# A change to a kernel

A Trainium2 kernel in Tile. Each change is traced through the code before it is run; then its result is given, and at the end why.

## The inputs

From the reference program:

~~~python
D_MODEL = 1024
BATCH = 1
SEQ = 512
DEPTH = 1
CTX_LEN = 256
GRID_W = 64
EPS = 1e-6
CHUNK = 128
A_GROUPS = 8
A_WIDTH = 1024
A_GROUP_DIM = A_WIDTH // A_GROUPS
N_HEADS = 16
N_KV_HEADS = 4
HEAD_DIM = 64
B_WIDTH = N_HEADS * HEAD_DIM
KV_WIDTH = N_KV_HEADS * HEAD_DIM
WINDOW = 128
BLOCK = 128
ROPE_BASE = 10000.0
N_EXPERTS = 16
CAPACITY_FACTOR = 2
D_EXPERT = 2048
OFF_U = 0
OFF_VA = OFF_U + A_WIDTH
OFF_Q = OFF_VA + A_WIDTH
OFF_K = OFF_Q + B_WIDTH
OFF_VB = OFF_K + KV_WIDTH
OFF_GATE = OFF_VB + KV_WIDTH
IN_COLS = OFF_GATE + 2 * D_MODEL
kernel_name = "hybrid_gmlp_window_gqa_ec_moe_dit"
_drawn_inputs = setup_inputs
def setup_inputs(seed: int = 0) -> dict:
    key = jax.random.key(seed)
    ks = jax.random.split(key, 24)
    f32 = jnp.float32
    D = D_MODEL
    def nrm(k, shape, s):
        return jax.random.normal(k, shape, f32) * s
    return {
        "x": nrm(ks[0], (BATCH, SEQ, D), 1.0),
        "c": nrm(ks[1], (BATCH, D), 1.0),
        "ctx": nrm(ks[2], (BATCH, CTX_LEN, D), 1.0),
        "c_ctx": nrm(ks[3], (D,), 1.0),
        "w_ada": nrm(ks[4], (DEPTH, D, 6 * D), 0.3 * D ** -0.5),
        "b_ada": nrm(ks[5], (DEPTH, 6 * D), 0.02),
        "norm1_g": 1.0 + nrm(ks[6], (DEPTH, D), 0.05),
        "w_in": nrm(ks[7], (DEPTH, D, IN_COLS), D ** -0.5),
        "b_merge_gate": nrm(ks[8], (DEPTH, 2 * D), 0.02),
        "gmlp_ln_g": 1.0 + nrm(ks[9], (DEPTH, A_WIDTH), 0.05),
        "gmlp_ln_b": nrm(ks[10], (DEPTH, A_WIDTH), 0.02),
        "w_spatial": nrm(ks[11], (DEPTH, A_GROUPS, CHUNK, CHUNK), CHUNK ** -0.5),
        "b_spatial": nrm(ks[12], (DEPTH, A_GROUPS, CHUNK), 0.02),
        "attn_sink": nrm(ks[13], (DEPTH, N_HEADS), 0.5),
        "w_proj_a": nrm(ks[14], (DEPTH, A_WIDTH, D), A_WIDTH ** -0.5),
        "w_proj_b": nrm(ks[15], (DEPTH, B_WIDTH, D), B_WIDTH ** -0.5),
        "w_out": nrm(ks[16], (DEPTH, D, D), D ** -0.5),
        "norm2_g": 1.0 + nrm(ks[17], (DEPTH, D), 0.05),
        "w_router": nrm(ks[18], (DEPTH, D, N_EXPERTS), D ** -0.5),
        "w_exp_gate": nrm(ks[19], (DEPTH, N_EXPERTS, D, D_EXPERT), D ** -0.5),
        "w_exp_up": nrm(ks[20], (DEPTH, N_EXPERTS, D, D_EXPERT), D ** -0.5),
        "w_exp_down": nrm(ks[21], (DEPTH, N_EXPERTS, D_EXPERT, D), D_EXPERT ** -0.5),
        "final_g": 1.0 + nrm(ks[22], (D,), 0.05),
    }
def setup_inputs(seed=0):
    import zlib
    import numpy as np
    out = dict(_drawn_inputs(seed))
    spreads = {}
    factors = {'ctx': 8.0,
     'c_ctx': 6.148,
     'b_ada': 5.619,
     'norm1_g': 8.0,
     'b_merge_gate': 8.0,
     'gmlp_ln_g': 8.0,
     'gmlp_ln_b': 8.0,
     'b_spatial': 8.0,
     'attn_sink': 8.0,
     'w_proj_b': 3.535,
     'norm2_g': 8.0}
    for name, (base, spread) in spreads.items():
        noise = np.random.default_rng([zlib.crc32(name.encode()), seed]).standard_normal(out[name].shape)
        drawn = base * np.exp(spread * noise) if base else spread * noise
        out[name] = __import__('jax').numpy.asarray(drawn.astype(out[name].dtype))
    for name, factor in factors.items():
        out[name] = (out[name] * factor).astype(out[name].dtype)
    return out
~~~

## The kernel

This version passes the check below. Parts that the changes do not touch are left out, as marked.

~~~python
import numpy as np
import concourse.bass as bass
import concourse.tile as tile
from concourse import mybir
F32 = mybir.dt.float32
F32R = mybir.dt.float32r
AF = mybir.ActivationFunctionType
ALU = mybir.AluOpType
AX = mybir.AxisListType
PSUM = bass.MemoryType.PSUM
P = 128
D = 1024
T = 512
NT = 4
CT = 2
KD = 8
H = 16
G = 4
DH = 64
E = 16
CAP = 64
DE = 2048
EPS = 1e-6
NEG = -1e30
NS = 26
KEEP = 24
PARTS = (0, 9, 11, 15, 24)
SLOTS = (
# ... lines 29 to 37 left out
TAB_MASK = 0
TAB_C = 1152
TAB_S = 1408
TAB_IOTA = 1664
TAB_ID = 1728
TAB_N = 1856
C_BADA = 0
C_N1 = 16
C_C = 24
C_CCTX = 32
C_BG = 40
C_N2 = 56
C_LG = 64
C_LB = 72
C_FG = 80
C_N = 88
C_FIRST = 40
def shape_tables():
# ... lines 56 to 71 left out
    iota = np.tile(np.arange(1, CAP + 1, dtype=np.float32), (P, 1))
    return np.concatenate([mask.reshape(P, -1), cos.reshape(P, -1), sin.reshape(P, -1),
                           iota, np.eye(P, dtype=np.float32)], axis=1).astype(np.float32)
def bc_rows(ap1d, n):
    return bass.AP(tensor=ap1d.tensor, offset=ap1d.offset, ap=[[0, P], [1, n]])
def layer(tc, I, out, dbg=None):
# ... lines 78 to 80 left out
    with ExitStack() as st:
        cp = st.enter_context(tc.tile_pool(name="cp", bufs=1))
        sm = st.enter_context(tc.tile_pool(name="sm", bufs=6))
        tiny = st.enter_context(tc.tile_pool(name="tiny", bufs=12))
        psb = st.enter_context(tc.tile_pool(name="psb", bufs=4, space=PSUM))
        ps2 = st.enter_context(tc.tile_pool(name="ps2", bufs=2, space=PSUM))
        st.enter_context(tc.manual_schedule())
        homes = iter(SLOTS)
        slots = ExitStack()
        slot_pools = {i: (slots if i < KEEP else st).enter_context(tc.tile_pool(name=f"slot{i}", bufs=1))
                      for i in (*range(KEEP, NS), *range(KEEP))}
        def W(dt=F32):
            return slot_pools[next(homes)].tile([P, 2048], dt, name="w")
        def S(dt=F32):
            return sm.tile([P, 512], dt, name="s")
        def V(n=4):
            t = tiny.tile([P, 16], F32, name="v")
            return t[:, :n]
        def B(dt=F32):
            return psb.tile([P, 512], dt, name="b")
        def B2():
            return ps2.tile([P, 1024], F32, name="b2")
        def split(hi, lo, raw, eng=dve):
            act.activation(hi, raw, AF.Copy)
            eng.tensor_tensor(lo, raw, hi.bitcast(F32), ALU.subtract)
        def mm3(o, sh, sl, mh, ml, first, last):
            pe.matmul(o, sh, mh, start=first, stop=False)
            pe.matmul(o, sh, ml, start=False, stop=False)
            pe.matmul(o, sl, mh, start=False, stop=last)
        tab = W()
        tab2 = cp.tile([P, TAB_N - TAB_IOTA], F32, name="tab2")
# ... lines 112 to 117 left out
        idr = cp.tile([P, P], F32R, name="idr")
        dve.tensor_copy(idr, idt)
        mhalf = cp.tile([P, 1], F32, name="mhalf")
# ... lines 121 to 123 left out
        silu_c = cp.tile([P, KD], F32, name="silu_c")
        vT = cp.tile([P, C_N], F32, name="vT")
        modT = cp.tile([P, 16, 2], F32, name="modT")
        sink = cp.tile([P, H], F32, name="sink")
# ... lines 128 to 149 left out
        def load(i):
            if i >= len(chunks) or i in raws:
                return
            r = W()
# ... lines 154 to 167 left out
        def prep(i, piece=None):
            if i >= len(chunks) or i in split_done and i not in partial:
                return
            load(i)
            by_row = lambda w: w.rearrange("p (k c) -> p k c", c=512 if i < 2 or i >= 30 else 256)
            if i not in split_done:
                split_done[i] = (by_row(W(F32R)), by_row(W(F32R)))
                partial[i] = 0
            hi, lo = split_done[i]
            k0 = partial[i]
            k1 = hi.shape[1] if piece is None else k0 + hi.shape[1] // 4
            split(hi[:, k0:k1], lo[:, k0:k1], by_row(raws[i])[:, k0:k1], dve if piece is None else gp)
            partial[i] = k1
            if k1 == hi.shape[1]:
                del partial[i]
        partial = {}
        tiles = {}
        def prep_tile(i):
            c, f = divmod(i, 2)
            if c >= 30 or i in tiles:
                return
            load(c)
            hl_ = W(F32R)
            rv = raws[c].rearrange("p (k c) -> p k c", k=KD)[:, :, f * P:(f + 1) * P]
            hi, lo = [hl_[:, x * D:(x + 1) * D].rearrange("p (k c) -> p k c", k=KD) for x in range(2)]
            split(hi, lo, rv)
            tiles[i] = (hi, lo)
        xs = [W(), W()]
# ... lines 196 to 204 left out
        def load_ada(h):
            for i in range(4):
                w = W()
                for j in range(2):
                    k = 2 * i + j
                    wv = w[:, j * D:(j + 1) * D].rearrange("p (m c) -> p m c", m=2)
                    src = I["w_ada"][0, k * P:(k + 1) * P, 0:2048].rearrange("p (m a c) -> a p m c", m=2, a=2)[h]
                    sp.dma_start(wv, src)
                ada[h, i] = w
# ... lines 214 to 221 left out
        sp.dma_start(rows2[C_LB - C_FIRST:C_LB - C_FIRST + 8, :], I["gmlp_ln_b"][0].rearrange("(r p) -> r p", p=P))
        sp.dma_start(rows2[C_FG - C_FIRST:C_FG - C_FIRST + 8, :], I["final_g"].rearrange("(r p) -> r p", p=P))
        def rstd_of(ss, n):
            m = V(1)
            dve.tensor_scalar(m, ss, 1.0 / n, EPS, ALU.mult, ALU.add)
            r = V(1)
            gp.tensor_tensor(r, m, mhalf, ALU.pow)
            return r
        def sum_sq(xt):
            scr = B2()
            ss = V(1)
            act.activation(scr, xt, AF.Square, accum_out=ss)
            return ss
        def scale_rows(xt, ss):
            r = rstd_of(ss, D)
            dve.tensor_scalar(xt, xt, r, None, ALU.mult)
# ... lines 238 to 244 left out
        def mod_rows(h, i):
            if i == 0:
                pms[h] = b2m[:, :512] if h else B()
            for m in range(2):
                for j in range(2):
                    o = 32 * (2 * j + m)
                    pe.matmul(pms[h][o:o + 32, :], sT[:, 2 * i + j, :], ada[h, i][:, j * D + m * 512:j * D + (m + 1) * 512],
                              start=(i == 0), stop=(i == 3))
        def mod_cols(h, fill=lambda: None):
# ... lines 254 to 261 left out
            mv = modT.rearrange("p (m q) c -> p m q c", m=2)[:, :, 4 * h:4 * h + 4]
            bv = vT[:, C_BADA:C_BADA + 16].rearrange("p (m q) -> p m q", m=2)[:, :, 4 * h:4 * h + 4]
            for c in range(2):
                dve.tensor_tensor(mv[:, :, :, c], ptv[:, 0, :, :, c], bv, ALU.add)
                dve.tensor_tensor(mv[:, :, :, c], ptv[:, 1, :, :, c], mv[:, :, :, c], ALU.add)
            for c in range(2):
                dve.scalar_tensor_tensor(mv[:, 1, :, c], mv[:, 1, :, c], 1.0,
                                         vT[:, C_N1 + 4 * h:C_N1 + 4 * h + 4], ALU.add, ALU.mult)
        def mod_x(h, preps=0):
            for k in range(4 * h, 4 * h + 5):
                if k < 4 * h + 4:
                    dve.tensor_scalar(hr(k), hr(k), modT[:, 8 + k, 0:1], modT[:, k, 0:1], ALU.mult, ALU.add)
                    act.activation(hh(k), hr(k), AF.Copy)
                    if k % 4 < preps:
                        prep(0, 0)
                if k > 4 * h:
                    dve.tensor_tensor(hl(k - 1), hr(k - 1), hh(k - 1).bitcast(F32), ALU.subtract)
        cr, chi, clo = W(), W(F32R), W(F32R)
        def mod_ctx(h):
            for k in range(4 * h, 4 * h + 4):
                c = slice(k * 256, (k + 1) * 256)
                dve.tensor_scalar(cr[:, c], cr[:, c], modT[:, 8 + k, 1:2], modT[:, k, 1:2], ALU.mult, ALU.add)
            c = slice(h * D, (h + 1) * D)
            split(chi[:, c], clo[:, c], cr[:, c])
        K2 = [W(F32R) for _ in range(3)]
        Vs = W()
        vv = Vs[:, :6 * 256].rearrange("p (t g d) -> p t g d", t=6, g=G)
        def rope(o, src, t, nh, eng=dve):
# ... lines 290 to 297 left out
            for b in range(2):
                sb_ = sinT[:, t, :, b, :][:, None].to_broadcast([P, nh, 2, 16])
                dve.tensor_tensor(tv[:, :, :, b, :], sv[:, :, :, 1 - b, :], sb_, ALU.mult)
            eng.tensor_tensor(o, o, tmp[:, :n], ALU.add)
        KS = {}
        def stack_keys(kt, src):
            kh, kl = S(F32R), S(F32R)
            KS[kt] = (kh, kl)
            khv = kh[:, :512].rearrange("p (g x d) -> p g x d", g=G, x=2)
            klv = kl[:, :512].rearrange("p (g x d) -> p g x d", g=G, x=2)
            sb_ = src.rearrange("p (g d) -> p g d", g=G)[:, :, None, :].to_broadcast([P, G, 2, DH])
            act.activation(khv, sb_, AF.Copy, scale=0.125)
            for x in range(2):
                dve.scalar_tensor_tensor(klv[:, :, x, :], src.rearrange("p (g d) -> p g d", g=G), 0.125,
                                         khv[:, :, x, :].bitcast(F32), ALU.mult, ALU.subtract)
        def turn_keys(kt):
            for x, kk in enumerate(KS.pop(kt)):
                p = B(F32R)
                for g in range(G):
                    pe.transpose(p[:, g * P:(g + 1) * P], kk[:, g * P:(g + 1) * P], idr)
                if kt < 2:
                    d = K2[2].rearrange("p (x g j q) -> p x g j q", x=2, g=G, j=2)[:, x, :, kt, :]
                else:
                    d = K2[x].rearrange("p (g j q) -> p g j q", g=G, j=NT)[:, :, kt - 2, :]
                act.activation(d, p.bitcast(F32).rearrange("p (g q) -> p g q", g=G), AF.Copy)
        def turn_rows():
            p = B2()
            n = C_N - C_FIRST
            pe.transpose(p[:, :n], rows2, idt[:n, :n])
            dve.tensor_copy(vT[:, C_FIRST:], p[:, :n])
        def turn_ctx():
            for i in range(4):
                p = B2()[:, :512]
                for j in range(2):
                    for t in range(CT):
                        k = 2 * i + j
                        pe.transpose(p[:, (2 * j + t) * P:(2 * j + t + 1) * P],
                                     xc[:, t * D + k * P:t * D + (k + 1) * P], idt)
                if i % 2:
                    act.activation(cr[:, i * 512:(i + 1) * 512], p, AF.Copy)
                else:
                    dve.tensor_copy(cr[:, i * 512:(i + 1) * 512], p)
# ... lines 340 to 344 left out
        for t in range(NT + 1):
            if t < NT:
                x_r[t] = rstd_of(x_ss[t], D)
            if t == NT - 1:
                dve.tensor_copy(vT[:, :C_FIRST], pv[:, :C_FIRST])
            if t:
                dve.tensor_scalar(xt_(t - 1), xt_(t - 1), x_r[t - 1], None, ALU.mult)
        act.activation(silu_c, vT[:, C_C:C_C + 8], AF.Silu)
        act.activation(sT[:, :, 0:1], silu_c[:, :, None], AF.Copy)
        act.activation(sT[:, :, 1:2], vT[:, C_CCTX:C_CCTX + 8, None], AF.Silu)
        for k in range(KD):
            p = B()
# ... lines 357 to 378 left out
        def project(kt, k):
            wh, wl = split_done[k // 4]
            if kt < 2:
                c0 = k * 256 + kt * P
                a, b = chi[:, c0:c0 + P], clo[:, c0:c0 + P]
            else:
                a, b = hh(k)[:, (kt - 2) * P:(kt - 1) * P], hl(k)[:, (kt - 2) * P:(kt - 1) * P]
            mm3(kp(kt), a, b, wh[:, k % 4, :], wl[:, k % 4, :], k == 0, k == KD - 1)
# ... lines 387 to 402 left out
        todo = [0, 1, 2, 3]
        mod_cols(1, lambda: [project(0, todo.pop(0)) for _ in range(2)])
        mod_x(1)
        kps[1] = B2()
# ... lines 407 to 412 left out
        def key_tile(kt):
            act.activation(vv[:, kt], kp(kt)[:, 256:].rearrange("p (g d) -> p g d", g=G), AF.Copy)
            if kt < 2:
                stack_keys(kt, kp(kt)[:, :256])
            else:
                kr = S()
                rope(kr[:, :256], kp(kt)[:, :256], kt - 2, G)
                stack_keys(kt, kr[:, :256])
# ... lines 421 to 428 left out
        QT = {}
        def project_tiles(ci, evict, ahead):
            for t in range(NT):
                wh, wl = split_done[ci]
                p = B()
                for k in range(KD):
                    mm3(p[:, :256], hh(k)[:, t * P:(t + 1) * P], hl(k)[:, t * P:(t + 1) * P],
                        wh[:, k, :], wl[:, k, :], k == 0, k == KD - 1)
                    if k % 2:
                        if stages:
                            stages.pop(0)()
                        if k == 1:
                            ahead(t)
# ... lines 442 to 456 left out
                def parts():
                    act.activation(q2v[:, :, 0, :], qrv, AF.Copy)
                    eng.tensor_tensor(q2v[:, :, 1, :], qrv, q2v[:, :, 0, :].bitcast(F32), ALU.subtract)
                def turn():
                    pt_ = B(F32R)
                    for h in range(4):
                        pe.transpose(pt_[:, h * P:(h + 1) * P], q2[:, h * P:(h + 1) * P], idr)
                    act.activation(qv[:, :, t * P:(t + 1) * P],
                                   pt_.bitcast(F32).rearrange("p (h t) -> p h t", h=4), AF.Copy)
                return [lambda: rope(qr[:, :256], p[:, :256], t, 4, eng), parts, lambda: None, turn]
            return project_tiles(ci, evict, lambda t: prep(ci + 1, t))
        VA = []
# ... lines 469 to 472 left out
            def evict(t, p):
                d = VA[t // 2][:, (t % 2) * D + c * 256:(t % 2) * D + (c + 1) * 256]
                return [lambda: act.activation(d, p[:, :256], AF.Copy)]
            def ahead(t):
                if c < 3:
                    prep(ci + 1, t)
                elif t in (0, 2):
                    prep_tile(20 + t // 2)
            return project_tiles(ci, evict, ahead)
        yb = []
        SMX = {}
        lg_slots = [W() for _ in range(3)]
        lg_bufs = [lg_slots[i // 3][:, (i % 3) * 644:(i % 3 + 1) * 644] for i in range(8)]
        def attn_scores(g, n):
# ... lines 487 to 492 left out
            for r in range(4):
# ... lines 494 to 504 left out
                dve.tensor_tensor_reduce(s[:, :w_], p[:, 256:256 + w_], mask[:, c0:c0 + w_],
                                         -1.0, sk, ALU.add, ALU.min, mx[:, r:r + 1])
                sm_t.append(s)
                yield
        def attn_exp(g, n):
            sm_t, mx, kts = SMX[g, n]
            w_ = len(kts) * P + 1
            den = V(4)
            SMX[g, n] += (den,)
            for r in range(4):
                act.activation(sm_t[r][:, :w_], sm_t[r][:, :w_], AF.Exp, bias=mx[:, r:r + 1], scale=-1.0,
                               accum_out=den[:, r:r + 1])
                yield
        def attn_norm(g, n):
            sm_t, mx, kts, den = SMX[g, n]
            w_ = len(kts) * P
            for r in range(4):
                if r % 2 == 0:
                    rd = V(2)
                    dve.reciprocal(rd, den[:, r:r + 2])
                if r == 3:
                    act.activation(sm_t[r][:, :w_], sm_t[r][:, :w_], AF.Copy, scale=rd[:, 1:2])
                else:
                    dve.tensor_scalar(sm_t[r][:, :w_], sm_t[r][:, :w_], rd[:, r % 2:r % 2 + 1], None, ALU.mult)
                yield
        def attn_out(g, blk):
            sm_t, mx, kts, den = SMX.pop((g, blk))
            if g % 2 == 0 and blk == 0:
                yb.append(W())
            y = B()
            ss = {}
            def weigh(j):
                s = ss.pop(j)
                for h in range(2):
                    pe.matmul(y[h * 64:(h + 1) * 64, :256], vv[:, kts[j], g, :], s[:, h * 256:(h + 1) * 256],
                              start=(j == 0), stop=(j == len(kts) - 1))
# ... lines 541 to 559 left out
        def filler():
            for g in range(1, G):
                yield from q_chunk(g)
            for c in range(4):
                yield from va_chunk(c)
# ... lines 565 to 597 left out
        while stages:
            stages.pop(0)()
        wsp, wst = W(), None
        wsr = wsp[:, :D].rearrange("p (g q) -> p g q", g=8)
# ... lines 602 to 613 left out
        def fold_bias():
            for a in range(2):
                p = B()
                pe.matmul(p, ones, wsT[:, a * 4:a * 4 + 4, :], start=True, stop=True)
                for g in range(a * 4, a * 4 + 4):
                    dve.scalar_tensor_tensor(bsp[:, g, :], p[:, g % 4 * P:(g % 4 + 1) * P], vT[:, C_LB + g:C_LB + g + 1],
                                             bsp[:, g, :], ALU.mult, ALU.add)
        va = lambda t: VA[t // 2][:, (t % 2) * D:(t % 2 + 1) * D]
        def ln_tile(t):
            act.activation(va(t), va(t), AF.Gelu_apprx_tanh)
            bs = V(12)
            for a in range(2):
                dve.bn_stats(bs[:, a * 6:a * 6 + 6], va(t)[:, a * 512:(a + 1) * 512])
            mv = V(2)
            dve.bn_aggr(mv, bs)
            m, r = V(1), V(1)
            dve.tensor_scalar(m, mv[:, 1:2], EPS, None, ALU.add)
            gp.tensor_tensor(r, m, mhalf, ALU.pow)
            dve.tensor_scalar(va(t), va(t), mv[:, 0:1], r, ALU.subtract, ALU.mult)
        ya_hi, ya_lo = [W(F32R), W(F32R)], [W(F32R), W(F32R)]
        us = {}
        def u_tile(g):
            wh, wl = tiles[20 + g]
            p = B()
            for k in range(KD):
                mm3(p, wh[:, k], wl[:, k], hh(k), hl(k), k == 0, k == KD - 1)
            prep_tile(22 + g)
            load((22 + g) // 2 + 1)
            us[g] = S()
            act.activation(us[g][:, :512], p, AF.Gelu_apprx_tanh)
        def mix_tile(g):
            u = us.pop(g)
            pmx = B()
            for n in range(NT):
                pe.matmul(pmx[:, n * P:(n + 1) * P], va(n)[:, g * P:(g + 1) * P], wsT[:, g, :], start=True, stop=True)
            tmp = S()
            dve.scalar_tensor_tensor(tmp[:, :512].rearrange("p (n q) -> p n q", n=NT),
                                     pmx.rearrange("p (n q) -> p n q", n=NT), vT[:, C_LG + g:C_LG + g + 1],
                                     bsp[:, g, None, :].to_broadcast([P, NT, P]), ALU.mult, ALU.add)
            dve.tensor_tensor(u[:, :512], u[:, :512], tmp[:, :512], ALU.mult)
            split(ya_hi[g // 4][:, (g % 4) * T:(g % 4 + 1) * T], ya_lo[g // 4][:, (g % 4) * T:(g % 4 + 1) * T],
                  u[:, :512])
        ln_tile(0)
# ... lines 657 to 668 left out
        sh2c, a2c, g2c = [cp.tile([P, KD], F32, name=n) for n in ("sh2c", "a2c", "g2c")]
        macc = {}
        a2x, sh2x, n2x = vT[:, 0:KD], vT[:, KD:2 * KD], vT[:, 3 * KD:4 * KD]
        sp.dma_start(n2x.rearrange("p (h j) -> p h j", h=2), I["norm2_g"][0].rearrange("(h p j) -> p h j", h=2, j=4))
        adas = {}
        def mod_load(i):
            if i >= 16:
                return
            h, k = divmod(i, KD)
            if k == 0:
                macc[h] = W()
                gp.memset(macc[h], 0.0)
                sp.dma_start(macc[h][0:1, :], I["b_ada"][0:1, 2048 + h * 2048:4096 + h * 2048])
            adas[i] = W()
            sp.dma_start(adas[i], I["w_ada"][0, k * P:(k + 1) * P, 2048 + h * 2048:4096 + h * 2048])
        def mod_step(i):
            h, k = divmod(i, KD)
            w = adas.pop(i)
            for a in range(2):
                c = slice(a * D, (a + 1) * D)
                dve.scalar_tensor_tensor(macc[h][:, c], w[:, c], silu_c[:, k:k + 1], macc[h][:, c], ALU.mult, ALU.add)
        msum = {}
        def mod_sum(h):
# ... lines 692 to 694 left out
            if h == 0:
                for a in range(2):
                    p = B()
                    c = slice(a * 512, (a + 1) * 512)
                    pe.matmul(p, ones, m[:, c], start=True, stop=True)
                    dve.tensor_copy(g1b[:, c], p)
            p = B()
            for j in range(4):
                pe.matmul(p[32 * j:32 * j + 32, :], ones[:, :32], m[:, j * 512:(j + 1) * 512], start=True, stop=True)
            msum[h] = S()
            dve.tensor_copy(msum[h], p)
        def mod_turn(h):
            by_4 = lambda v: v.rearrange("p (j q) -> p j q", q=4)
            def turned(cols):
                p = B()
                for q in range(4):
                    pe.transpose(p[:, q * P:(q + 1) * P], msum[h][:, cols(q)], idt)
                return p.rearrange("p (q j c) -> p j q c", q=4, j=4)[:, :, :, 0]
            pv = turned(lambda q: slice(q * P, (q + 1) * P))
            px = turned(lambda q: slice(q, 512, 4))
            if h == 0:
                dve.tensor_copy(by_4(sh2c), pv[:, 2:])
                dve.tensor_copy(by_4(sh2x), px[:, 2:])
            else:
                dve.scalar_tensor_tensor(by_4(a2x), px[:, :2], 1.0, by_4(n2x), ALU.add, ALU.mult)
                dve.scalar_tensor_tensor(by_4(a2c), pv[:, :2], 1.0, by_4(vT[:, C_N2:C_N2 + KD]), ALU.add, ALU.mult)
                dve.tensor_copy(by_4(g2c), pv[:, 2:])
                wt = S()[:, :KD * E].rearrange("p (k e) -> p k e", k=KD)
                dve.tensor_tensor(wt, wr, sh2c[:, :, None].to_broadcast([P, KD, E]), ALU.mult)
                dve.tensor_tensor(wr, wr, a2c[:, :, None].to_broadcast([P, KD, E]), ALU.mult)
                dve.tensor_reduce(part, wt.rearrange("p k e -> p e k"), axis=AX.X, op=ALU.add)
        pos = cp.tile([P, NT, E], F32, name="pos")
        part = pos[:, 1]
        def shift_logits():
            ones = S()[:, :P]
            gp.memset(ones, 1.0)
            p = B()
            pe.matmul(p[:, :E], ones, part, start=True, stop=True)
            dve.tensor_copy(lc, p[:, :E])
        mA = [W(), W()]
# ... lines 735 to 739 left out
        wr = cp.tile([P, KD, E], F32, name="wr")
        lc = cp.tile([P, E], F32, name="lc")
        sp.dma_start(wr, I["w_router"][0].rearrange("(k p) e -> p k e", p=P))
        mod_load(0)
        for side in range(2):
            yh, yl = (yah, yal) if side == 0 else (ybh, ybl)
            for c in range(4):
                i0 = 28 + side * 16 + 4 * c
                if side == 1 and c % 2 == 0:
                    mg_hi.append(W(F32R))
                    mg_lo.append(W(F32R))
                zs = []
                for u_ in range(4):
                    f = 2 * c + u_ % 2
                    wh, wl = tiles[i0 + u_]
                    p = B()
                    ah, al = (hh, hl) if u_ < 2 else (yh, yl)
                    for k in range(KD):
                        mm3(p, wh[:, k], wl[:, k], ah(k), al(k), k == 0, k == KD - 1)
                    prep_tile(i0 + u_ + 2)
                    load((i0 + u_ + 2) // 2 + 1)
                    if side == 0:
                        mod_load(c * 4 + u_ + 1)
                    if side == 1 and c == 0 and u_ == 0:
                        yb_hi, yb_lo = [W(F32R), W(F32R)], [W(F32R), W(F32R)]
                        for i in range(2):
                            split(yb_hi[i], yb_lo[i], yb[i])
                    if u_ < 2:
                        z = S()
                        zs.append(z)
                        act.activation(z, p, AF.Sigmoid, bias=vT[:, C_BG + side * 8 + f:C_BG + side * 8 + f + 1])
                    else:
                        z = zs[u_ - 2]
# ... lines 773 to 775 left out
                        else:
                            dve.tensor_tensor(z, p, z, ALU.mult)
                            dve.tensor_tensor(z, m, z, ALU.add)
                            split(mg_hi[f // 4][:, (f % 4) * T:(f % 4 + 1) * T],
                                  mg_lo[f // 4][:, (f % 4) * T:(f % 4 + 1) * T], z)
                    if side == 0:
# ... lines 782 to 786 left out
                    if (side, c, u_) == (1, 2, 1):
                        shift_logits()
                    if side == 1 and c == 3 and u_ in (1, 2):
                        for q in range(4):
                            prep(29 + u_, q)
# ... lines 792 to 798 left out
        NP = E * 24
        GATE, ROWS = 15, 0
# ... lines 801 to 805 left out
        def slot(i, n=1):
            a = max(p for p in PARTS if p <= i)
            return parts[a][:, (i - a) * 2048:(i - a + n) * 2048]
        def longest(t):
            if t < KEEP:
                return 4
            if t < 48 or t >= NP - 4:
                return 1
            return 2 if t < 96 or t >= NP - 8 else 4
        runs = []
        t, before = 0, {}
        for src, m in blocks:
            a = 0
            while a < m:
                n = 1
                while a + n < m and n < longest(t) and home[t + n] == home[t] + n and home[t + n] not in PARTS:
                    n += 1
                need = max(before.get(home[t + x], -1) for x in range(n)) + 1
# ... lines 824 to 829 left out
        def load_runs(wanted):
            while coming and wanted(coming[0]):
                t, n, src, _ = coming.pop()
                sp.dma_start(slot(home[t], n), src)
                coming.extend([r for r in [next(runs, None)] if r])
        def open_ring():
            slots.close()
            for a, b in zip(PARTS, PARTS[1:]):
                pool = st.enter_context(tc.tile_pool(name=f"part{a}", bufs=1, reuse_waits="tile"))
                parts[a] = pool.tile([P, (b - a) * 2048], F32, name="part")
            load_runs(lambda r: r[0] < KEEP)
        mgh = lambda k: mg_hi[k // 4][:, (k % 4) * T:(k % 4 + 1) * T]
        mgl = lambda k: mg_lo[k // 4][:, (k % 4) * T:(k % 4 + 1) * T]
        acc = [W(), W()]
        xacc = lambda t: acc[t // 2][:, (t % 2) * D:(t % 2 + 1) * D]
        for t in range(NT):
            sp.dma_start(xacc(t), I["x"][0, t * P:(t + 1) * P, :])
        load(32)
        load(33)
        xnw = []
        xn = lambda t: xnw[t // 2][:, (t % 2) * D:(t % 2 + 1) * D]
        rstd2 = cp.tile([P, NT], F32, name="rstd2")
        aff = cp.tile([P, NT, E], F32, name="aff")
        def out_cols(t, c0, n, hooks):
            p = B()[:, :n]
            for k in range(KD):
                wh, wl = split_done[30 + c0 // 512 * 2 + k // 4]
                c = slice(c0 % 512, c0 % 512 + n)
                mm3(p, mgh(k)[:, t * P:(t + 1) * P], mgl(k)[:, t * P:(t + 1) * P], wh[:, k % 4, c], wl[:, k % 4, c],
                    k == 0, k == KD - 1)
                if k + 1 in hooks:
                    hooks[k + 1]()
            return p
        def add_cols(t, c0, n, p):
            c = slice(c0, c0 + n)
            u = S()[:, :n]
            dve.tensor_tensor(u, p, g1b[:, c], ALU.mult)
            dve.tensor_tensor(xacc(t)[:, c], xacc(t)[:, c], u, ALU.add)
            scr = S()
            s1 = V(1)
            act.activation(scr[:, :n], xacc(t)[:, c], AF.Square, accum_out=s1)
            return s1
        def add_squares(t, c0, n, s1):
            m = V(1)
            if t in MS:
                dve.scalar_tensor_tensor(m, s1, 1.0 / D, MS[t], ALU.mult, ALU.add)
            else:
                dve.tensor_scalar(m, s1, 1.0 / D, EPS, ALU.mult, ALU.add)
            MS[t] = m
            if c0 + n == D:
                gp.tensor_tensor(rstd2[:, t:t + 1], m, mhalf, ALU.pow)
        MS = {}
        XT = {}
        lgb = [B2(), B2()]
        lg = lambda t: lgb[t // 2][:, (t % 2) * 512:(t % 2) * 512 + E]
        def turn_cols(t, c0, n, eng):
            p = B()
            for k in range(n // P):
                pe.transpose(p[:, k * P:(k + 1) * P], xacc(t)[:, c0 + k * P:c0 + (k + 1) * P], idt)
            XT[t, c0] = S()
            if eng is act:
                act.activation(XT[t, c0][:, :n], p[:, :n], AF.Copy)
            else:
                dve.tensor_copy(XT[t, c0][:, :n], p[:, :n])
        strips = {}
        fold = pos[:, 0]
        dve.tensor_reduce(fold, idt.rearrange("p (j c) -> p c j", j=4)[:, :E], axis=AX.X, op=ALU.add)
        def logit_cols(t, c0, n):
            x = XT.pop((t, c0))
            if n == 512:
                p = B()
                w = wr.rearrange("p k e -> p (k e)")
                for k in range(4):
                    pe.matmul(p[32 * k:32 * k + 32, :P], w[:, k * E:k * E + 32], x[:, k * P:(k + 1) * P],
                              start=True, stop=True)
                dve.tensor_copy(x[:, :P], p[:, :P])
                strips[t] = x
                return
            for i in range(n // P):
                k = c0 // P + i
                pe.matmul(lg(t), x[:, i * P:(i + 1) * P], wr[:, k, :], start=False, stop=(k == KD - 1))
        def add_strips(t):
            pe.matmul(lg(t), strips.pop(t)[:, :P], fold, start=True, stop=False)
        cur = [S(), S()]
        def soft_exp(t):
            l = V(E)
            dve.scalar_tensor_tensor(l, lg(t), rstd2[:, t:t + 1], lc, ALU.mult, ALU.add)
            nm = V(1)
            dve.tensor_reduce(nm, l, axis=AX.X, op=ALU.max, negate=True)
            ex, sm_ = V(E), V(1)
            act.activation(ex, l, AF.Exp, bias=nm, accum_out=sm_)
            return ex, sm_
        def soft_end(t, ex, sm_):
            rs = V(1)
            dve.reciprocal(rs, sm_)
            dve.tensor_scalar(aff[:, t, :], ex, rs, None, ALU.mult)
        def turn_aff(ts):
            p = B()
            for t in ts:
                pe.transpose(p[:E, t * P:(t + 1) * P], aff[:, t, :], idt)
            c = slice(ts[0] * P, (ts[-1] + 1) * P)
            if len(ts) > 1:
                act.activation(cur[0][:E, c], p[:E, c], AF.Copy)
            else:
                dve.tensor_copy(cur[0][:E, c], p[:E, c])
        def keep_warm(after, n=3):
            w = B()
            pe.matmul(w[:8, :8], after[:E, :8], one_t[:, :8], start=True, stop=True)
            w = B()
            for _ in range(n):
                pe.matmul(w, idr, idr[:, None, :].to_broadcast([P, 4, P]), start=True, stop=True)
        one_t = S()[:E]
        gp.memset(one_t, 1.0)
        act.activation(V(1), mhalf, AF.Exp)
        units = [(t, c0, n) for c0, n in ((0, 512), (512, 256), (768, 256)) for t in range(NT)]
        for i, (t, c0, n) in enumerate(units):
            before = units[i - 1] if i else None
            hooks = {4: lambda: turn_cols(*before, act), 7: lambda: logit_cols(*before)} if i else {}
            if strips:
                hooks[3] = lambda: add_strips(units[i - 2][0])
            p = out_cols(t, c0, n, hooks)
            soft = soft_exp(t - 1) if c0 == 768 and t else None
            s1 = add_cols(t, c0, n, p)
            if soft:
                soft_end(t - 1, *soft)
            add_squares(t, c0, n, s1)
            if i < 2:
                for q in range(4):
                    prep(32 + i // 1, q)
        turn_cols(*units[-1], dve)
        turn_aff([0, 1, 2])
        logit_cols(*units[-1])
        soft_end(3, *soft_exp(3))
        turn_aff([3])
        open_ring()
        for i in range(CAP // 8):
            m8 = V(8)
            a, b = cur[i % 2], cur[1 - i % 2]
            dve.max(m8[:E], a[:E, :T])
            dve.match_replace(b[:E, :T], m8[:E], a[:E, :T], -1.0)
            if i > 2:
                keep_warm(m8)
        sel, cs = S(), S()
        dve.tensor_scalar(sel[:E, :T], cur[0][:E, :T], 0.0, None, ALU.is_lt)
        keep_warm(sel, 4)
        pp = [B(), B()]
        for a in range(2):
            c = slice(a * 256, (a + 1) * 256)
            dve.tensor_tensor_scan(cs[:E, c], one_t[:, c], sel[:E, c], cs[:E, 255:256] if a else 0.0, ALU.mult, ALU.add)
            if a == 0:
                keep_warm(cs, 2)
            dve.tensor_tensor(sel[:E, c], cs[:E, c], sel[:E, c], ALU.mult)
            for t in (2 * a, 2 * a + 1):
                pe.transpose(pp[a][:, t % 2 * E:(t % 2 + 1) * E], sel[:E, t * P:(t + 1) * P], idt[:E, :E])
        for a in range(2):
            act.activation(pos[:, 2 * a:2 * a + 2], pp[a][:, :2 * E].rearrange("p (t e) -> p t e", t=2), AF.Copy)
        XE = {}
        def one_hot(e, scale=None):
            oh = S()[:, :512].rearrange("p (t s) -> p t s", t=NT)
            for t in range(NT):
                o = oh[:, t].rearrange("p (h s) -> p h s", h=2)
                if scale is None:
                    dve.tensor_scalar(o, iota, pos[:, t, e:e + 1], None, ALU.is_equal)
                else:
                    dve.tensor_scalar(o, iota, pos[:, t, e:e + 1], scale[:, t:t + 1], ALU.is_equal, ALU.mult)
            return oh
        def to_modulated(e, p, ks, c0=0):
            for k in ks:
                j, h = k % 4, k // 4
                dve.tensor_scalar(XE[e][0][:, j, h], p[:, j * P - c0 + h * CAP:j * P - c0 + (h + 1) * CAP],
                                  a2x[:, k:k + 1], sh2x[:, k:k + 1], ALU.mult, ALU.add)
        def by_feature():
            return S()[:, :512].rearrange("p (j h s) -> p j h s", j=4, h=2)
        def gather_first():
            oh = one_hot(0, rstd2)
            ps, xe = [B(), B()], S()
            XE[0] = by_feature(), None
            def part(a, t):
                for h in range(2):
                    x = xacc(t)[:, h * 512:(h + 1) * 512].rearrange("p (c b j) -> p b c j", b=2, j=2)[:, a]
                    pe.matmul(ps[a][h * 64:(h + 1) * 64, :256], oh[:, t, :64], x,
                              start=(t == 0), stop=(t == NT - 1))
            for a, t in ((0, 0), (1, 0), (0, 1), (1, 1), (0, 2), (0, 3)):
                part(a, t)
            dve.tensor_copy(xe[:, :P], ps[0][:, :P])
            act.activation(xe[:, P:256], ps[0][:, P:256], AF.Copy)
            part(1, 2)
            part(1, 3)
            act.activation(xe[:, 256:512], ps[1][:, :256], AF.Copy)
            pt = [B(), B()]
            for j in range(4):
                c = slice(j // 2 * 256 + j % 2, (j // 2 + 1) * 256, 2)
                pe.transpose(pt[j // 2][:, j % 2 * P:(j % 2 + 1) * P], xe[:, c], idt)
            for ks in ((0, 1), (2, 3), (4, 5), (6, 7)):
                a = ks[0] // 2 % 2
                to_modulated(0, pt[a], ks, a * 256)
        OH = {}
        def pick(e):
            OH[e] = (one_hot(e, None if xnw else rstd2), xn if xnw else xacc)
        def gather(e):
            oh, rows_ = OH.pop(e)
            p = B()
            for t in range(NT):
                for h in range(2):
                    pe.matmul(p[h * 64:(h + 1) * 64, :], oh[:, t, :64], rows_(t)[:, h * 512:(h + 1) * 512],
                              start=(t == 0), stop=(t == NT - 1))
            XE[e] = xe = S()
            dve.tensor_copy(xe[:, :P], p[:, :P])
            act.activation(xe[:, P:512], p[:, P:], AF.Copy)
        def gather_turn(e):
            xe = XE[e]
            p = B()
            for j in range(4):
                pe.transpose(p[:, j * P:(j + 1) * P], xe[:, j::4], idt)
            XE[e] = by_feature(), None
            to_modulated(e, p, range(KD))
        def gather_rest(e):
            ohv = one_hot(e, aff[:, :, e])
            pt_ = B()
            for t in range(NT):
                pe.transpose(pt_[:, t * P:(t + 1) * P], ohv[:, t], idt)
            oht = S()
            act.activation(oht[:, :512], pt_, AF.Copy)
            XE[e] = (XE[e][0], oht)
        g2w = []
        def diag_rows(cols, a, w):
            ones = S()[:, :w]
            gp.memset(ones, 1.0)
            dg = S()
            gp.tensor_tensor(dg.rearrange("p (k c) -> p k c", k=4), idt[:, None, :].to_broadcast([P, 4, P]),
                             cols[:, a * 4:a * 4 + 4, None].to_broadcast([P, 4, P]), ALU.mult)
            return ones, dg
        def spread(o, cols):
            for a in range(2):
                ones, dg = diag_rows(cols, a, P)
                p = B()
                pe.matmul(p, ones, dg, start=True, stop=True)
                dve.tensor_copy(o[:, a * 512:(a + 1) * 512], p)
        def spread_halves(o, cols):
            p = B()
            for a in range(2):
                ones, dg = diag_rows(cols, a, 64)
                pe.matmul(p[a * 64:(a + 1) * 64, :], ones, dg, start=True, stop=True)
            dve.tensor_copy(o, p)
        def settle_gate():
            spread_halves(g2w[0][:, :512], g2c)
        def settle_rows():
            xnw.extend([slot(ROWS), slot(ROWS + 1)])
            for t in range(NT):
                act.activation(xn(t), xacc(t), AF.Copy, scale=rstd2[:, t:t + 1])
        def take(i):
            if i == 3 * KD + 2:
                settle_rows()
            load_runs(lambda r: r[3] <= i)
            return slot(home[i])
        HT = {}
        def up_half(e, before):
            xt = XE[e][0]
            pp_ = []
            for m in range(2):
                p = B2()
                pp_.append(p)
                for k in range(KD):
                    w = take(e * 24 + m * 8 + k)
                    x = xt[:, k % 4, k // 4, :]
                    wv = w.rearrange("p (h c n j) -> p h n c j", h=2, n=2, j=4)
                    for n in range(2):
                        for h in range(2):
                            pe.matmul(p[h * 64:(h + 1) * 64, n * 512:(n + 1) * 512], x, wv[:, h, n],
                                      start=(k == 0), stop=(k == KD - 1))
                    if e == E - 1 and m == 1 and k in (2, 4):
                        for c in range(2):
                            preset(k // 2 - 1, c)
                    if m == 1 and k == 4 and e + 1 < E:
                        pick(e + 1)
                    if before and m == 0 and k in (3, 6):
                        add_rows(*before, (0, 1) if k == 3 else (2, 3))
            hs = []
            for n in range(2):
                s = S()
                act.activation(s[:, :512], pp_[0][:, n * 512:(n + 1) * 512], AF.Silu)
                dve.tensor_tensor(s[:, :512], s[:, :512], pp_[1][:, n * 512:(n + 1) * 512], ALU.mult)
                hs.append(s)
            HT[e] = hs
        def turn_hidden(e):
            hT = []
            both = B2() if e == E - 1 else None
            for n in range(2):
                p = B() if both is None else both[:, n * 512:(n + 1) * 512]
                for j in range(4):
                    pe.transpose(p[:, j * P:(j + 1) * P], HT[e][n][:, j:512:4], idt)
                s = g2w[0][:, D + n * 512:D + (n + 1) * 512]
                if n:
                    act.activation(s, p, AF.Copy)
                else:
                    dve.tensor_copy(s, p)
                hT.append(s.rearrange("p (j h s) -> p j h s", j=4, h=2))
            HT[e] = hT
        def down(e, between):
            hT = HT[e]
            if e == E - 1:
                yb2 = B2()
                y = yb2[:, :512]
                LAST[3, 1], LAST[3, 0] = y, yb2[:, 512:]
            else:
                y = B()
            for i in range(KD):
                w = take(e * 24 + 16 + i)
                for j in range(2):
                    (h, n), r = divmod(i // 2, 2), i % 2 * 2 + j
                    for c in range(2):
                        pe.matmul(y[c * 64:(c + 1) * 64, :], hT[n][:, r, h, :],
                                  w[:, j * D + c * 512:j * D + (c + 1) * 512],
                                  start=(i == 0 and j == 0), stop=(i == KD - 1 and j == 1))
                between(i)
            if e == E - 1:
                preset(3, 0)
            yw = S()[:, :512]
            dve.tensor_tensor(yw, y, g2w[0][:, :512], ALU.mult)
            return yw
        LAST, two = {}, []
        def preset(t, c):
            if (t, c) not in LAST:
                LAST[t, c] = B()
            pe.matmul(LAST[t, c], idt, xacc(t)[:, c * 512:(c + 1) * 512], start=True, stop=False)
        def put_back(e, yw, ts):
            ps = {}
            for t in ts:
                for c in range(2):
                    ps[t, c] = B()
                    r = slice(c * 64, (c + 1) * 64)
                    pe.matmul(ps[t, c], XE[e][1][r, t * P:(t + 1) * P], yw[r, :], start=True, stop=True)
            return ps
        def add_rows(e, yw, ts):
            ps = put_back(e, yw, ts)
            for (t, c), p in ps.items():
                x = xacc(t)[:, c * 512:(c + 1) * 512]
                dve.tensor_tensor(x, x, p, ALU.add)
        gather_first()
        pend = None
        for e in range(E):
            if e == E - 1:
                fg = xnw[0][:, :D]
                spread(fg, vT[:, C_FG:C_FG + KD])
            up_half(e, pend)
            if e + 1 < E:
                gather(e + 1)
            if e == 0:
                g2w.append(slot(GATE))
            turn_hidden(e)
            if e + 1 < E:
                gather_turn(e + 1)
            def ahead(i):
                if i == 1 and e == 0:
                    gather_rest(0)
                if i == 2 and e == 0:
                    settle_gate()
                if i == 4 and e + 1 < E:
                    gather_rest(e + 1)
                if i == 1 and e == E - 1:
                    two.append(B2())
                    for c in range(2):
                        LAST[2, c] = two[0][:, c * 512:(c + 1) * 512]
                        preset(2, c)
            pend = (e, down(e, ahead))
        e, yw = pend
        scr = S()
        sq, fr = {}, {}
        cols = lambda t, c: xacc(t)[:, c * 512:(c + 1) * 512]
        def finish(t, c):
            r = slice(c * 64, (c + 1) * 64)
            alone = (t, c) == (3, 1)
            pe.matmul(LAST[t, c], XE[e][1][r, t * P:(t + 1) * P], yw[r, :], start=alone, stop=True)
        def add_last():
            dve.tensor_tensor(cols(3, 1), cols(3, 1), LAST[3, 1], ALU.add)
            LAST[3, 1] = cols(3, 1)
        def squares(t):
            for c in ((0, 1) if t != 2 else (0,)):
                s1 = sq[t, c] = V(1)
                p, o = (LAST[t, c], scr[:, :512]) if t != 2 else (two[0], xacc(t))
                act.activation(o, p, AF.Square, scale=1.0 / 32, accum_out=s1)
            m = V(1)
            if t != 2:
                dve.scalar_tensor_tensor(m, sq[t, 0], EPS, sq[t, 1], ALU.add, ALU.add)
            else:
                dve.tensor_scalar(m, sq[t, 0], EPS, None, ALU.add)
            fr[t] = V(1)
            gp.tensor_tensor(fr[t], m, mhalf, ALU.pow)
        def close(t):
            for c in range(2):
                dve.scalar_tensor_tensor(cols(t, c), LAST[t, c], fr[t], fg[:, c * 512:(c + 1) * 512], ALU.mult, ALU.mult)
            sp.dma_start(out[0, t * P:(t + 1) * P, :], xacc(t))
        for t in (0, 1, 3, 2):
            for c in range(2):
                finish(t, c)
        squares(0)
        add_last()
        close(0)
        squares(1)
        squares(3)
        close(1)
        squares(2)
        close(3)
        close(2)
_INS = ["x", "c", "ctx", "c_ctx", "w_ada", "b_ada", "norm1_g", "w_in", "b_merge_gate", "gmlp_ln_g", "gmlp_ln_b",
        "w_spatial", "b_spatial", "attn_sink", "w_proj_a", "w_proj_b", "w_out", "norm2_g", "w_router",
        "w_exp_gate", "w_exp_up", "w_exp_down", "final_g"]
def kernel(**inputs):
    import concourse.bacc as bacc
    from concourse.bass_utils import run_bass_kernel_spmd
    nc = bacc.Bacc("TRN2", target_bir_lowering=False, num_devices=1, dynamic_dma_scratch_size=64)
    arrays, aps = {}, {}
    for name in _INS + ["tab"]:
        a = shape_tables() if name == "tab" else np.ascontiguousarray(inputs[name])
        arrays[f"in_{name}_dram"] = a
        aps[name] = nc.dram_tensor(f"in_{name}_dram", a.shape, mybir.dt.from_np(a.dtype), kind="ExternalInput").ap()
    o = nc.dram_tensor("out_0_dram", (1, T, D), F32, kind="ExternalOutput").ap()
    with tile.TileContext(nc) as tc:
        layer(tc, aps, o)
    r = run_bass_kernel_spmd(nc, [arrays], core_ids=[0])
    return r.results[0]["out_0_dram"]
~~~

## The check

Each version is built for the chip and then run in the instruction-level simulator with its race detector on. The run must end, and the outputs must be finite and agree with the reference within bounds. A version can fail by a data race, a semaphore race, a deadlock, NaN or inf, wrong values, a read of memory that it has not written, or a refusal by the build. The simulator fills memory that was never written with NaN and refuses most reads of bytes that still belong to an earlier tile. Tile gives a tile its slot at its first write; tiles of one tag take their slots in the order in which the code first writes them, while other ready work may be reordered; a deadlock over slots is found when the kernel is built.

## Change 1, to the kernel above

~~~diff
--- before.py
+++ after.py
@@ -1027,7 +1027,7 @@
         def pick(e):
             OH[e] = (one_hot(e, None if xnw else rstd2), xn if xnw else xacc)
         def gather(e):
-            oh, rows_ = OH.pop(e)
+            oh, rows_ = OH[e]
             p = B()
             for t in range(NT):
                 for h in range(2):
@@ -1044,11 +1044,13 @@
             XE[e] = by_feature(), None
             to_modulated(e, p, range(KD))
         def gather_rest(e):
-            ohv = one_hot(e, aff[:, :, e])
+            oh, rows_ = OH.pop(e, (None, None))
+            last = e == E - 1
+            ohv = one_hot(e, aff[:, :, e] if last else None) if last or rows_ is not xn else oh
             pt_ = B()
             for t in range(NT):
                 pe.transpose(pt_[:, t * P:(t + 1) * P], ohv[:, t], idt)
-            oht = S()
+            oht = S(F32 if last else F32R)
             act.activation(oht[:, :512], pt_, AF.Copy)
             XE[e] = (XE[e][0], oht)
         g2w = []
@@ -1100,6 +1102,8 @@
                     if e == E - 1 and m == 1 and k in (2, 4):
                         for c in range(2):
                             preset(k // 2 - 1, c)
+                    if m == 1 and k == 0 and e == E - 1:
+                        spread(fg, vT[:, C_FG:C_FG + KD])
                     if m == 1 and k == 4 and e + 1 < E:
                         pick(e + 1)
                     if before and m == 0 and k in (3, 6):
@@ -1146,7 +1150,11 @@
                 preset(3, 0)
             yw = S()[:, :512]
             dve.tensor_tensor(yw, y, g2w[0][:, :512], ALU.mult)
-            return yw
+            if e == E - 1:
+                return yw
+            yh, yl = S(F32R)[:, :512], S(F32R)[:, :512]
+            split(yh, yl, yw)
+            return yh, yl
         LAST, two = {}, []
         def preset(t, c):
             if (t, c) not in LAST:
@@ -1157,20 +1165,21 @@
             for t in ts:
                 for c in range(2):
                     ps[t, c] = B()
-                    r = slice(c * 64, (c + 1) * 64)
-                    pe.matmul(ps[t, c], XE[e][1][r, t * P:(t + 1) * P], yw[r, :], start=True, stop=True)
+                for x in range(2):
+                    for c in range(2):
+                        r = slice(c * 64, (c + 1) * 64)
+                        pe.matmul(ps[t, c], XE[e][1][r, t * P:(t + 1) * P], yw[x][r, :], start=(x == 0), stop=(x == 1))
             return ps
         def add_rows(e, yw, ts):
             ps = put_back(e, yw, ts)
             for (t, c), p in ps.items():
                 x = xacc(t)[:, c * 512:(c + 1) * 512]
-                dve.tensor_tensor(x, x, p, ALU.add)
+                dve.scalar_tensor_tensor(x, p, aff[:, t, e:e + 1], x, ALU.mult, ALU.add)
         gather_first()
         pend = None
         for e in range(E):
             if e == E - 1:
                 fg = xnw[0][:, :D]
-                spread(fg, vT[:, C_FG:C_FG + KD])
             up_half(e, pend)
             if e + 1 < E:
                 gather(e + 1)
~~~

### Trace

1. The diff, hunk by hunk.
- `gather`: `OH.pop(e)` becomes `OH[e]`, so the one-hot can have a later reader.
- `gather_rest`: pops `OH` with a default. It reuses `oh`, or builds an unscaled one-hot, or for e = 15 builds the `aff`-scaled one. `oht` is F32R except for e = 15. Tag "s" in pool `sm` (6 slots).
- `up_half`: `spread(fg, ...)` is added at e = 15, m = 1, k = 0.
- `down`: for e < 15 it returns a pair `yh, yl` (two more "s" tiles) made by `split`.
- `put_back`: two accumulating matmuls per bank instead of one.
- `add_rows`: multiplies by `aff[:, t, e:e+1]` and adds.
- Expert loop: `spread` before `up_half` is removed.

2. Does `gather_rest` always find the right one-hot? For e = 0 nothing is picked, since `gather_first` uses its own `oh`. The pop gives `(None, None)`, `None is not xn` is true, and `one_hot(0, None)` is built. For e = 1, `pick(1)` runs at e = 0, m = 1, k = 4. `settle_rows` runs at `i == 26`, which is e = 1, m = 0, k = 2, so `xnw` is still empty and the pick is `rstd2`-scaled with `xacc`. `rows_ is not xn` is then true and a fresh unscaled one-hot is made. For e = 2, `pick(2)` comes at take index 24 + 8 + 4 = 36, after 26, so it is unscaled with `xn`, and reuse is correct. e = 3 to 14 repeat this. For e = 15, `last` forces `one_hot(15, aff[:, :, 15])`.

3. Is the weight applied exactly once? For e = 0..14, `oht` holds 0 or 1, and `add_rows` multiplies row p of block t by `aff[:, t, e:e+1]`; its partitions are the tokens, as in the output of the matmul over `XE[e][1][r, t * P:(t + 1) * P]`. The e passed is `pend[0]`, the previous expert, matching `XE[e][1]`. For e = 15, `finish` uses scaled `oht` with plain `yw`, and no multiply follows. Once in every case.

4. Types in the matmuls. `put_back` runs only for e = 0..14: `oht` is F32R, written by `act.activation`, and `yh`, `yl` are F32R, written by ACT and DVE in `split`. Both operands agree. `finish` has F32 `oht`, F32 `yw`, and `preset` used F32 `idt` and `xacc`; these agree too. The transposes read F32 `ohv` with F32 `idt` into F32 PSUM, and ACT converts afterwards. In `split`, `hi.bitcast(F32)` on a slice is the form already applied to slices such as `chi[:, c]`.

5. Precision. Ones and zeros are exact in any rounding. `yh` is the rounded value and `yl` is the remainder, so the sum restores `yw` up to the rounding of the remainder. Multiplying by `aff` after the scatter rather than before is only a different rounding. No wrong values arise here.

6. PSUM groups in `put_back`. For one t, the order is x=0,c=0; x=0,c=1; x=1,c=0; x=1,c=1. `ps[t, 0]` and `ps[t, 1]` are separate `B()` tiles, each a full bank. Does a start flag of c = 1 clear c = 0's bits? The Trainium skill's PSUM page says that a first matmul clears only its own bank over the quadrants written, so the open group of the other bank stays. The same page warns about different row tiles writing one bank together: row half c writes only `ps[t, c]`, so each bank sees one row tile. Four banks are live for two values of t, equal to `bufs=4`, the same count as before.

7. The DVE instruction in `add_rows`: in0 is PSUM `p`, in1 is SBUF `x`, the scalar is [P, 1] in SBUF, and the output is `x` in place at the same addresses. One PSUM tensor input is within the rule. All start at partition 0, so the different-quadrant case does not arise. `aff` was filled by `soft_end` for t = 0..3 before `open_ring`, and lives in `cp`.

8. Slots of tag "s". Would strict rotation lock? In the old loop an `oht` outlived more than six later tiles, so the slots come from a free pool and the live count decides. Middle trip, e = 5:
- Start of `up_half(5)`: xt(5), oht(4), oht(5), yh, yl = 5.
- After `add_rows` at k = 3 and 6: xt(5), oht(5) = 2.
- `pick(6)`: 3. The `hs` pair: at most 5, then xt(5) ends after its last matmul, leaving 4.
- `gather(6)`: xe makes 5, namely oht(5), oh(6), hs0, hs1, xe.
- `turn_hidden` frees hs: 3. `by_feature`: 4, then xe ends: 3.
- `gather_rest(6)`: oht(6) makes 4, then oh(6) ends: 3.
- `yw` 4, `yh` 5, `yl` 6, then `yw` ends: 5.

The peak is six of six, and no seventh tile is written before `add_rows` frees three.

9. First trip. At `down(0)`, i = 1: oh(1) has no reader after `gather(1)`, so xt(1), ohv, oht(0) = 3. `settle_gate` at i = 2 adds `ones` and `dg`: 4, and at most 6 with both pairs. At i = 4, `gather_rest(1)`: xt(1), oht(0), ohv, oht(1) = 4, then 3. The three `yw` tiles make 6. This fits.

10. Last trips. `down(14)`: oht(14), xt(15), ohv, oht(15) = 4, then 3, and three more for `yw`, `yh`, `yl` make 6. The old place of `spread` would now start from 5 live and need `ones` and `dg`, 7 together, with the release only inside `up_half`. The new place, m = 1, k = 0, is after both `add_rows` calls: xt(15), oht(15) plus 2, at most plus 4, gives 6. That closes the suspected lock.

11. Is the moved `spread` sound otherwise? `fg` is assigned in `layer` before `up_half(15, ...)`, so the closure is bound. It overwrites xn(0), last read by `gather(15)` in trip 14, which Tile orders. `vT[:, C_FG:C_FG + KD]` is columns 80..87, and printed later writes reach only columns 0..15 and 24..31. Its two banks are read by `dve.tensor_copy` before `preset` at k = 2 and 4 takes the four `B()` slots, and the next reader of `fg` is `close`. The two B2 tiles of `up_half` are untouched.

12. Left-out lines in `attn_scores` and `mod_sum` precede these phases and do not decide anything here. The Trainium skill does not say that a float32r matmul may not use 64 rows starting at partition 64.

13. Forecast: no fault was found. The riskiest new access is the first write of `yl`, which takes the sixth and last "s" slot. It is closed by the `oh` pop and reuse in `gather_rest` (no scaled copy stays live) and by moving `spread` behind `add_rows`. The version should pass.

Verdict before the run: it passes the check (chance of passing: 89 in 100).

### Result

The version passed the check.

## Why change 1 passed

A near version deadlocked:

~~~text
DeadlockException: Deadlock detected!
Tile s_8701 (needed by I-8702, InstTensorTensor from kernel.py::1061) is waiting for a slot of tag 's' (without tag= or offset=, a tile's tag is its name) of pool 'sm' (bufs=6); all of that tag's slots are held by s_8468, s_8635, s_8677, s_8695, s_8696, s_8699.
If the tiles on a line above must be live at the same time, raise bufs= for their tag or give some of them another tag.
  line 1255, in kernel: with tile.TileContext(nc) as tc:
~~~

From that version to this one:

~~~diff
--- before.py
+++ after.py
@@ -1103,4 +1103,6 @@
                         for c in range(2):
                             preset(k // 2 - 1, c)
+                    if m == 1 and k == 0 and e == E - 1:
+                        spread(fg, vT[:, C_FG:C_FG + KD])
                     if m == 1 and k == 4 and e + 1 < E:
                         pick(e + 1)
@@ -1179,5 +1181,4 @@
             if e == E - 1:
                 fg = xnw[0][:, :D]
-                spread(fg, vT[:, C_FG:C_FG + KD])
             up_half(e, pend)
             if e + 1 < E:
~~~

The rule comes from the message and the code. Tag 's' of pool 'sm' has `bufs=6`, and a tile keeps its slot until its last reader is done.

The tight place is the start of trip e = 15. Five tiles are live: xt(15), oht(14), oht(15), `yh` and `yl`. The oht(14), `yh`, `yl` trio is released only by `add_rows(*before, ...)`, which runs inside `up_half` at m = 0, k = 3 and 6.

In the near version `spread(fg, ...)` stood before `up_half(e, pend)`. Its `ones` took the sixth slot, and `dg` needed a seventh. That fits the message: six holders, and s_8701 waiting, needed by an InstTensorTensor, likely the `gp.tensor_tensor` in `diag_rows`. The holders s_8695, s_8696 and s_8699 are likely `yh`, `yl` and `ones`. The readers that would free the trio are PE matmuls written after `spread`'s own matmul, which needs `dg`, and `tc.manual_schedule()` keeps each engine in written order, so the slot could never come.

The passing version calls `spread` under `if m == 1 and k == 0 and e == E - 1:`. By then both `add_rows` calls are written. Only xt(15) and oht(15) must stay, and the two `ones`/`dg` pairs bring the count to at most six. `fg` is still written long before `close` reads it.

The trace in hindsight. The forecast was right. Step 10 decided it: five live plus `ones` and `dg` is "7 together", which the near run confirms with six holders and one waiter. Its counts for the new place, two plus at most four, recount correctly, as do those of steps 8 and 9.

Step 13 is false in "It is closed by the `oh` pop and reuse in `gather_rest`". A rebuilt unscaled one-hot would also have its last reader in the transposes, before `yw`, so `yl` would be the sixth tile either way. Moving `spread` does not bear on the write of `yl` either, since both places of the call come after `down(14)`; the move only saves the later write of `dg`. The release of `yw` after `split` and of the older trio in `add_rows` keeps the bound.

The result settles for the build and simulator the doubt in step 12 about float32r on 64 rows from partition 64. It settles nothing about a chip.

To carry over. When a change makes a tile live across a loop trip, as the `yh`/`yl` pair does here, count the live tiles of that tag at every helper called before the readers that free it, including calls made only in the last trip.
